# A change to a kernel

A Trainium2 kernel in Tile. Each change is traced through the code before it is run; then its result is given, and at the end why.

## The inputs

From the reference program:

~~~python
D_MODEL = 1024
BATCH = 1
SEQ = 256
DEPTH = 2
N_EVEN = (DEPTH + 1) // 2
N_ODD = DEPTH // 2
D_FF = 2816
EPS = 1e-6
ROPE_THETA = 500000.0
HEAD_DIM = 64
ROT_DIM = HEAD_DIM // 4
Q_BLOCK = 128
NEG = -1e30
BIG = 1e30
LRU_WIDTH = D_MODEL // 2
LRU_BLOCKS = 8
LRU_BLOCK_DIM = LRU_WIDTH // LRU_BLOCKS
CONV_WIDTH = 4
LRU_C = 8.0
MOBA_HEADS = (D_MODEL // 2) // HEAD_DIM
MOBA_WIDTH = MOBA_HEADS * HEAD_DIM
MOBA_BLOCK = 256
MOBA_TOPK = 3
IN0_WIDTH = 2 * LRU_WIDTH + 3 * MOBA_WIDTH
MIX0_WIDTH = LRU_WIDTH + MOBA_WIDTH
NSA_HEADS = D_MODEL // HEAD_DIM
NSA_KV_GROUPS = 2
NSA_HPG = NSA_HEADS // NSA_KV_GROUPS
CMP_LEN = 32
CMP_STRIDE = 16
SEL_BLOCK = 64
SEL_TOPK = 16
WINDOW = 512
CMP_HIDDEN = 128
NSA_QD = NSA_HEADS * HEAD_DIM
NSA_KVD = NSA_KV_GROUPS * HEAD_DIM
IN1_WIDTH = NSA_QD + 6 * NSA_KVD + 3 * NSA_HEADS
MIX1_WIDTH = NSA_QD
kernel_name = "hybrid_lru_moba_nsa_macaron_adaln"
_drawn_inputs = setup_inputs
def setup_inputs(seed: int = 0) -> dict:
    key = jax.random.key(seed)
    ks = jax.random.split(key, 24)
    f32 = jnp.float32
    D = D_MODEL
    def nrm(k, shape, s):
        return s * jax.random.normal(k, shape, f32)
    a8 = jax.random.uniform(ks[14], (N_EVEN, LRU_WIDTH), f32, 0.9, 0.999)
    sig = a8 ** (1.0 / LRU_C)
    return {
        "x": nrm(ks[0], (BATCH, SEQ, D), 1.0),
        "c": nrm(ks[1], (BATCH, D), 1.0),
        "mod_w": nrm(ks[2], (DEPTH, D, 9 * D), 0.5 * D ** -0.5),
        "mod_b": nrm(ks[3], (DEPTH, 9 * D), 0.02),
        "norm_g": 1.0 + nrm(ks[4], (DEPTH, 3, D), 0.05),
        "ffn_w1": nrm(ks[5], (DEPTH, 2, D, 2 * D_FF), D ** -0.5),
        "ffn_w2": nrm(ks[6], (DEPTH, 2, D_FF, D), D_FF ** -0.5),
        "mix0_in_w": nrm(ks[7], (N_EVEN, D, IN0_WIDTH), D ** -0.5),
        "lru_conv_w": nrm(ks[8], (N_EVEN, CONV_WIDTH, LRU_WIDTH), CONV_WIDTH ** -0.5),
        "lru_conv_b": nrm(ks[9], (N_EVEN, LRU_WIDTH), 0.02),
        "lru_wa": nrm(ks[10], (N_EVEN, LRU_BLOCKS, LRU_BLOCK_DIM, LRU_BLOCK_DIM), LRU_BLOCK_DIM ** -0.5),
        "lru_ba": nrm(ks[11], (N_EVEN, LRU_BLOCKS, LRU_BLOCK_DIM), 0.02),
        "lru_wx": nrm(ks[12], (N_EVEN, LRU_BLOCKS, LRU_BLOCK_DIM, LRU_BLOCK_DIM), LRU_BLOCK_DIM ** -0.5),
        "lru_bx": nrm(ks[13], (N_EVEN, LRU_BLOCKS, LRU_BLOCK_DIM), 0.02),
        "lru_lambda": jnp.log(sig) - jnp.log1p(-sig),
        "mix0_out_w": nrm(ks[15], (N_EVEN, MIX0_WIDTH, D), MIX0_WIDTH ** -0.5),
        "mix1_in_w": nrm(ks[16], (N_ODD, D, IN1_WIDTH), D ** -0.5),
        "cmp_pos": nrm(ks[17], (N_ODD, 2, CMP_LEN, HEAD_DIM), 0.1),
        "cmp_w1": nrm(ks[18], (N_ODD, 2, CMP_LEN * HEAD_DIM, CMP_HIDDEN), (CMP_LEN * HEAD_DIM) ** -0.5),
        "cmp_w2": nrm(ks[19], (N_ODD, 2, CMP_HIDDEN, HEAD_DIM), CMP_HIDDEN ** -0.5),
        "mix1_out_w": nrm(ks[20], (N_ODD, MIX1_WIDTH, D), MIX1_WIDTH ** -0.5),
        "final_norm_g": 1.0 + nrm(ks[21], (D,), 0.05),
    }
def setup_inputs(seed=0):
    import zlib
    import numpy as np
    out = dict(_drawn_inputs(seed))
    spreads = {}
    factors = {'norm_g': 2.819, 'lru_conv_b': 4.719, 'lru_ba': 8.0, 'lru_bx': 8.0, 'cmp_pos': 7.337}
    for name, (base, spread) in spreads.items():
        noise = np.random.default_rng([zlib.crc32(name.encode()), seed]).standard_normal(out[name].shape)
        drawn = base * np.exp(spread * noise) if base else spread * noise
        out[name] = __import__('jax').numpy.asarray(drawn.astype(out[name].dtype))
    for name, factor in factors.items():
        out[name] = (out[name] * factor).astype(out[name].dtype)
    return out
~~~

## The kernel

This version passes the check below. Parts that the changes do not touch are left out, as marked.

~~~python
from contextlib import ExitStack
import numpy as np
import concourse.bass as bass
import concourse.tile as tile
from concourse import mybir
from concourse._compat import with_exitstack
F32 = mybir.dt.float32
F32R = mybir.dt.float32r
BF16 = mybir.dt.bfloat16
ACTF = mybir.ActivationFunctionType
ALU = mybir.AluOpType
AX = mybir.AxisListType
P = 128
D = 1024
KD = 8
S = 256
# ... lines 17 to 22 left out
HEAD = 6
# ... lines 24 to 42 left out
class Stream:
# ... lines 44 to 51 left out
        self.split = {}
# ... lines 53 to 61 left out
    def step(self):
        nc = self.nc
        if self.ptr >= len(self.items):
            return False
        kind, i = self.items[self.ptr]
        raw = self.raw.pop(self.ptr)
        if kind == "w":
            pool, bufs = self.extra if i in range(SPL_BUFS, SPL_BUFS + XTRA) else (self.pool, SPL_BUFS)
            h = pool.tile([P, 1024], F32R, tag="wh", name="wh", bufs=bufs)
            l = pool.tile([P, 1024], F32R, tag="wl", name="wl", bufs=bufs)
            nc.scalar.activation(out=h, in_=raw, func=ACTF.Copy)
            n = 2 if i in self.halved else 1
            for o in range(0, 1024, 1024 // n):
                cols = slice(o, o + 1024 // n)
                nc.vector.tensor_tensor(out=l[:, cols], in0=raw[:, cols], in1=h.bitcast(F32)[:, cols],
                                        op=ALU.subtract)
            self.split[i] = (h, l)
        else:
            nc.vector.scalar_tensor_tensor(
                out=self.junk, in0=raw, scalar=1.0, in1=self.cond, op0=ALU.mult, op1=ALU.mult,
                accum_out=self.modraw[i // 8][:, i % 8:i % 8 + 1])
            self.done_m.add(i)
        self.ptr += 1
        self.issue()
        return True
    def need(self, i):
        while i not in self.split:
            assert self.step(), "stream blocked"
        return self.split[i]
    def need_m(self, i):
        while i not in self.done_m:
            assert self.step(), "stream blocked"
    def free(self, i):
        assert i == self.n_free
        del self.split[i]
        self.n_free += 1
@with_exitstack
def hybrid_trunk_kernel(ctx: ExitStack, tc: tile.TileContext, xT, c, wst, mst, prm_d, cst_d, wab_d, cw1_d, cw2_d,
                        out_d, n0, n1):
    nc = tc.nc
    V, A, PE, G = nc.vector, nc.scalar, nc.tensor, nc.gpsimd
    const = ctx.enter_context(tc.tile_pool(name="const", bufs=1))
# ... lines 104 to 110 stand in the diff
        banks4.close()
# ... lines 112 to 118 stand in the diff
        return psq["y"].tile([P, 512], F32, tag="y", name="y")
# ... lines 120 to 126 stand in the diff
        mm(out, a[0], b[0], start)
        mm(out, a[0], b[1], False)
        mm(out, a[1], b[0], False, stop)
    def move(out, in_):
        nc.sync.dma_start(out=out.bitcast(F32), in_=in_.bitcast(F32))
    def split(h, l, src):
        A.activation(out=h, in_=src, func=ACTF.Copy)
        V.tensor_tensor(out=l, in0=src, in1=h.bitcast(F32), op=ALU.subtract)
# ... lines 135 to 138 left out
    cond = const.tile([P, D], F32, name="cond")
    nc.sync.dma_start(out=cond[0:1], in_=c.partition_broadcast(1))
    x = const.tile([P, KD, S], F32, name="x")
# ... lines 142 to 152 left out
    HH = const.tile([P, KD, S + 2], F32R, name="HH")
    HL = const.tile([P, KD, S + 2], F32R, name="HL")
# ... lines 155 to 167 left out
    def preload(func, after):
        A.activation(out=dummy, in_=after, func=func, scale=0.0, bias=epst)
# ... lines 170 to 196 left out
    st = Stream(nc, wp, junk, cond, wst, mst, modraw, items, halved)
    nc.sync.dma_start(out=cst[:, 0:P], in_=cst_d[:, 0:P])
    st.issue()
    ident = C("ident")
    tri = C("tri")
# ... lines 202 to 207 left out
        V.tensor_scalar(out=mx, in0=lam, scalar1=-1.0, scalar2=0.0, op0=ALU.mult, op1=ALU.max)
        V.scalar_tensor_tensor(out=al, in0=lam, scalar=-1.0, in1=lam, op0=ALU.mult, op1=ALU.min)
        A.activation(out=y, in_=al, func=ACTF.Exp)
        V.tensor_scalar(out=z, in0=y, scalar1=2.0, scalar2=None, op0=ALU.add)
        V.reciprocal(out=z, in_=z)
        V.tensor_tensor(out=z, in0=z, in1=y, op=ALU.mult)
        V.tensor_tensor(out=z2, in0=z, in1=z, op=ALU.mult)
        V.tensor_scalar(out=po, in0=z2, scalar1=1.0 / 19.0, scalar2=1.0 / 17.0, op0=ALU.mult, op1=ALU.add)
# ... lines 216 to 218 left out
        V.tensor_tensor(out=po, in0=po, in1=z, op=ALU.mult)
        V.scalar_tensor_tensor(out=po, in0=po, scalar=2.0, in1=mx, op0=ALU.mult, op1=ALU.add)
        V.tensor_scalar(out=sp8, in0=po, scalar1=8.0, scalar2=None, op0=ALU.mult)
        V.tensor_scalar(out=nsp8, in0=po, scalar1=-8.0, scalar2=None, op0=ALU.mult)
    softplus()
    rows = [ps(), ps()]
# ... lines 225 to 227 left out
        A.activation(out=cond[:, o:o + D // 2], in_=rows[o // 512], func=ACTF.Silu)
# ... lines 229 to 236 left out
    def gain(l, i, k0=0, k1=KD):
# ... lines 238 to 294 left out
            rbs = tmp.tile([P, S], F32, tag="rbs", name="rbs", bufs=1)
            A.activation(out=rbs, in_=self.bank[:, S:2 * S], func=ACTF.Copy)
            return rbs
    def update(d, accs, gate):
        V.scalar_tensor_tensor(out=x[:, d], in0=accs[d // 2][:, d % 2 * S:d % 2 * S + S], scalar=gate[:, d:d + 1],
                               in1=x[:, d], op0=ALU.mult, op1=ALU.add)
    def transition(prev, amp, shift, p0, lag):
        steps, accs, gate, after = prev
# ... lines 303 to 306 left out
        banks = []
# ... lines 308 to 341 left out
        for _ in range(4):
# ... lines 343 to 351 left out
        rbs = sts.bcast()
# ... lines 353 to 357 left out
    def make_h(ks, rbs, amp, shift, hook=None):
        ts = {}
# ... lines 360 to 371 left out
    def ffn(name, l, i, prev):
        p0 = base[name]
# ... lines 374 to 377 left out
        accs = [None] * 4
# ... lines 379 to 403 left out
        if prev is None:
# ... lines 405 to 415 left out
            rbs = sts.bcast()
            amp = const.tile([P, 8], F32, name="amp00")
            shift = modv[0]
# ... lines 419 to 421 left out
            banks = [ps() for _ in range(4)] + [oa() for _ in range(HEAD - 4)]
            ready_q = 0
            for k in range(KD):
# ... lines 425 to 429 left out
                more = range(ready_q, min(2 * HEAD, 2 * k + 2))
# ... lines 431 to 448 left out
        else:
            amp, shift = params(l, i)
            parts = {}
            def load(j):
                ba, bb = banks[2 * j], banks[2 * j + 1]
# ... lines 454 to 456 left out
                V.tensor_tensor(out=ta, in0=ba[:, 0:S], in1=rbs, op=ALU.mult)
                A.activation(out=sab[:, 0:1], in_=ba[:, S:S + 1], func=ACTF.Copy)
                V.tensor_tensor(out=tb, in0=bb[:, 0:S], in1=rbs, op=ALU.mult)
                A.activation(out=sab[:, 1:2], in_=bb[:, S:S + 1], func=ACTF.Copy)
                s = pool.tile([P, S], F32, tag="s", name="s", bufs=2)
                A.activation(out=s, in_=ta, func=ACTF.Silu, bias=sab[:, 0:1])
                parts[j] = tb, sab, s
            def gated(j):
                tb, sab, s = parts.pop(j)
                g = pool.tile([P, S], F32, tag="g", name="g", bufs=2)
                V.scalar_tensor_tensor(out=g, in0=tb, scalar=sab[:, 1:2], in1=s, op0=ALU.add, op1=ALU.mult)
                gh = pool.tile([P, S], F32R, tag="gh", name="gh", bufs=HEAD)
                gl = pool.tile([P, S], F32R, tag="gl", name="gl", bufs=HEAD)
                A.activation(out=gh, in_=g, func=ACTF.Copy)
# ... lines 471 to 477 stand in the diff
                        preload(ACTF.Silu, rbs[:, 0:1])
                    if k == 4:
                        load(0)
                make_h(range(KD), rbs, amp, shift, hook)
                st.need(p0 + 6)
                load(1)
                st.need(p0 + 7)
                for f in [gated(j) for j in range(2)]:
                    f()
        for j in range(head, NFF):
            if prev is not None and j == head:
                bank = ob()
                for k in range(KD):
                    for half in range(2):
                        w1(j, half, k, bank)
                for h in "ab":
                    st.free(idx[h, j])
            else:
                bank = ps()
                for half in range(2):
                    for k in range(KD):
# ... lines 499 to 505 left out
            if j == NFF - 3:
                gate = gate_of(l, i)
                if (l, i) != (1, 2):
                    params(l + i // 2, (i + 1) % 3)
        def step(b):
            for d in (2 * b, 2 * b + 1):
                o_tile(NFF - 2, d)
                o_tile(NFF - 1, d)
            if b == 3:
                st.free(idx["o", NFF - 2])
                st.free(idx["o", NFF - 1])
                fp.__exit__(None, None, None)
        return [lambda b=b: step(b) for b in range(4)], accs, gate, gs[NFF - 1][0][:, 0:1].bitcast(F32)
    def attention(jobs, ap, filler):
        n = len(jobs)
        state = {}
        def scores(t):
            if jobs[t]["scores"] is None:
                return
            for n, parts in enumerate(jobs[t]["scores"]()):
                nm = ap.tile([P, 2], F32, tag="nm", name="nm", bufs=4)
                p = ap.tile([P, 3 * P], F32, tag="p", name="p", bufs=4)
                for s, o, w, c in ((parts[0], 0, P, 0), (parts[1], P, 2 * P, 1)):
                    V.tensor_tensor_reduce(p[:, o:o + w], s, tri[:, 2 * P - w:2 * P], -1.0, 3.0e38,
                                           ALU.add, ALU.min, nm[:, c:c + 1])
                sm = ap.tile([P, 2], F32, tag="sm", name="sm", bufs=4)
                state[t + n] = (nm, p, sm)
        def exps(t):
            nm, p, sm = state[t]
            for o, w, c in ((0, P, 0), (P, 2 * P, 1)):
                A.activation(out=p[:, o:o + w], in_=p[:, o:o + w], func=ACTF.Exp, scale=-1.0, bias=nm[:, c:c + 1],
                             accum_out=sm[:, c:c + 1])
        def norm(t):
            nm, p, sm = state[t]
            V.reciprocal(out=sm, in_=sm)
            if jobs[t]["gate"] is not None:
                V.tensor_tensor(out=sm, in0=sm, in1=jobs[t]["gate"], op=ALU.mult)
            for o, w, c in ((0, P, 0), (P, 2 * P, 1)):
                V.tensor_scalar(out=p[:, o:o + w], in0=p[:, o:o + w], scalar1=sm[:, c:c + 1], scalar2=None,
                                op0=ALU.mult)
        def trans(t):
            nm, p, sm = state.pop(t)
            pt = ps()
            for b in range(3):
                PE.transpose(pt[:, b * P:(b + 1) * P], p[:, b * P:(b + 1) * P], ident)
            th = ap.tile([P, 3 * P], F32, tag="pt", name="pt", bufs=3)
            if n > 16 and t % 6 == 0:
                V.tensor_copy(out=th, in_=pt[:, 0:3 * P])
            else:
                A.activation(out=th, in_=pt[:, 0:3 * P], func=ACTF.Copy)
            state[t] = th
        def pv(t):
            th = state.pop(t)
            jb = jobs[t]
            y = jb["y"]()
            mm(y[:, 0:S], jb["v"](0), th[:, 0:2 * P], jb["first"])
            mm(y[:, P:S], jb["v"](1), th[:, 2 * P:3 * P], False, jb["last"])
            if jb["done"] is not None:
                jb["done"]()
        for t in range(n + 4):
            if 0 <= t - 1 < n:
                exps(t - 1)
            if 0 <= t - 2 < n:
                norm(t - 2)
            if 0 <= t - 4 < n:
                pv(t - 4)
            if 0 <= t - 3 < n:
                trans(t - 3)
# ... lines 574 to 581 stand in the diff
        V.tensor_tensor(out=t1, in0=z, in1=C("ropec"), op=ALU.mult)
        V.tensor_tensor(out=t2, in0=rp[:, 0:S], in1=C("ropes"), op=ALU.mult)
        V.tensor_tensor(out=t1, in0=t1, in1=t2, op=ALU.add)
        return t1
    def gather(z, q):
        for e in range(2):
            nc.sync.dma_start(out=z[64 * e:64 * e + 64], in_=q[64 * e:64 * e + 16].rearrange("p i t -> p (i t)"))
    def scatter(q, z):
        for e in range(2):
            nc.sync.dma_start(out=q[64 * e:64 * e + 16].rearrange("p i t -> p (i t)"), in_=z[64 * e:64 * e + 64])
    def proj(idx, out, between=()):
        w = st.need(idx)
        for k in range(KD):
            mm3(out, at(w, k), hk(k), k == 0, k == KD - 1)
            if k < len(between):
                between[k]()
        st.free(idx)
    def proj2(i0, i1, o0, o1):
        w = [st.need(i0), st.need(i1)]
        for k in range(KD):
# ... lines 602 to 605 left out
    class OutProj:
# ... lines 607 to 619 left out
        def ready(self, k, src):
            self.y[k] = [self.pool.tile([P, S], F32R, tag=t, name=t, bufs=self.bufs) for t in ("yh", "yl")]
            split(*self.y[k], src)
            self.todo += [(k, d) for d in range(KD)]
        def some(self, n):
            while n > 0 and self.todo and self.todo[0][0] != KD - 1:
                self.one(*self.todo.pop(0))
                n -= 1
        def step(self, b):
            if b == 0:
                self.some(100)
            for d in (2 * b, 2 * b + 1):
                self.one(KD - 1, d)
    def mixer0(prev):
        amp, shift = params(0, 1)
        p0 = base["m0"]
        with in_order():
            qb, rbs = transition(prev, amp, shift, p0, 3)
            make_h(range(KD), rbs, amp, shift)
            st.need(p0 + 6)
        mp_ = tc.tile_pool(name="m0", bufs=1)
        mp = mp_.__enter__()
        op = OutProj(p0 + 20, mp, 6)
        qf = [mp.tile([P, 4, S], F32, name=f"qf{w}") for w in range(2)]
        vp = mp.tile([P, 2, 4, 192], F32, name="vp")
        G.memset(vp[:, :, :, 64:128], 0.0)
        with tc.tile_pool(name="lru", bufs=1) as lp:
            wab = lp.tile([P, 4, 2, P], F32, name="wab")
            nc.sync.dma_start(out=wab, in_=wab_d)
            xc = lp.tile([P, 4, S], F32, name="xc")
            rg = lp.tile([P, 4, S], F32, name="rg")
            ig = lp.tile([P, 4, S], F32, name="ig")
            aa = lp.tile([P, 4, S], F32, name="aa")
            th = lp.tile([P, 4, S], F32, name="th")
            sb = lp.tile([P, 4], F32, name="sb")
            z = [lp.tile([P, S], F32, name=f"z{w}") for w in range(2)]
            side = []
            def drain(budget):
                while side and budget > 0:
                    cost, f = side.pop(0)
# ... lines 660 to 666 stand in the diff
            def q_done(t):
                V.tensor_scalar(out=qf[0][:, t], in0=aa[:, t], scalar1=sb[:, t:t + 1], scalar2=0.125, op0=ALU.add,
                                op1=ALU.mult)
                if t == 3:
                    gather(z[0], qf[0])
            def conv(t, src):
                w = PR("cw")[:, 4 * t:4 * t + 4]
                A.activation(out=xc[:, t], in_=src, func=ACTF.Identity, scale=w[:, 3:4], bias=PR("cb")[:, t:t + 1])
                for s in (1, 2, 3):
                    V.scalar_tensor_tensor(out=xc[:, t, s:S], in0=src[:, 0:S - s], scalar=w[:, 3 - s:4 - s],
                                           in1=xc[:, t, s:S], op0=ALU.mult, op1=ALU.add)
            def gates(t):
                b = ob()
                mm(b[:, 0:S], wab[:, t, 0], xc[:, t], True, True)
                mm(b[:, S:2 * S], wab[:, t, 1], xc[:, t], False, True)
                A.activation(out=rg[:, t], in_=b[:, 0:S], func=ACTF.Sigmoid, bias=PR("ba")[:, t:t + 1])
                A.activation(out=ig[:, t], in_=b[:, S:2 * S], func=ACTF.Sigmoid, bias=PR("bx")[:, t:t + 1])
            def decay(t):
                A.activation(out=aa[:, t], in_=rg[:, t], func=ACTF.Exp, scale=nsp8[:, t:t + 1])
                A.activation(out=th[:, t], in_=rg[:, t], func=ACTF.Tanh, scale=sp8[:, t:t + 1])
# ... lines 687 to 752 left out
        jobs = []
        cur = {}
        for hd in range(8):
            i, e = hd // 2, hd % 2
            rows = slice(64 * e, 64 * e + 64)
            def ytile(i=i, e=e):
                if e == 0:
                    cur[i] = ybank()
                return cur[i]
            def done(i=i):
                b = cur.pop(i)
                op.ready(4 + i, b[:, 0:S])
            def scores(i=i, rows=rows):
                s = ps()
                q, k = qf[0][rows, i], qf[1][rows, i]
                mm(s[:, 0:P], q[:, 0:P], k[:, 0:P], True, True)
                mm(s[:, P:3 * P], q[:, P:2 * P], k, False, True)
                return [(s[:, 0:P], s[:, P:3 * P])]
# ... lines 771 to 773 left out
        def filler(t):
            op.some(5 if t < 6 else 4)
        banks_for("att0", 3, 1)
        attention(jobs, ap, filler)
        gate = gate_of(0, 1)
        params(0, 2)
        def step(b):
            op.step(b)
            if b == 3:
                ap_.__exit__(None, None, None)
                mp_.__exit__(None, None, None)
                banks_for("psp", 4, 0)
        return [lambda b=b: step(b) for b in range(4)], op.accs, gate, op.y[KD - 1][0][:, 0:1].bitcast(F32)
    def mixer1(prev):
        amp, shift = params(1, 1)
        p0 = base["m1"]
        with in_order():
            banks, rbs = transition(prev, amp, shift, p0, 3)
            make_h(range(KD), rbs, amp, shift)
            st.need(p0 + 6)
# ... lines 794 to 804 stand in the diff
        vb4 = mp.tile([P, 4, P], F32, name="vb4")
        pc = [mp.tile([P, 2 * P], F32, name=f"pc{w}") for w in range(2)]
        cw2 = mp.tile([P, 2, P], F32, name="cw2")
# ... lines 808 to 821 stand in the diff
            m = cp.tile([P, 4, S], F32, name="m")
            sb = cp.tile([P, 4], F32, name="sb")
            kc = cp.tile([P, 2, S], F32, name="kc")
            b0, b1 = oa(), oa()
            proj2(p0 + 4, p0 + 5, b0[:, 0:S], b1[:, 0:S])
            for q in range(4):
                V.tensor_tensor(out=m[:, q], in0=banks[q][:, 0:S], in1=rbs, op=ALU.mult)
# ... lines 829 to 872 stand in the diff
                pos = PR("pos")[:, 16 * w:16 * w + 16]
                for half in range(2):
                    rows = slice(64 * half, 64 * half + 64)
                    for g in range(2):
                        a = (kc if g == half else kx)[rows, w]
                        src = bass.AP(tensor=a.tensor, offset=a.offset + half,
                                      ap=[list(a.ap[0]), [2, 16], [16, 15]])
# ... lines 880 to 926 stand in the diff
                            in1=cm.unsqueeze(2).to_broadcast([P, 2, 8, 16]), op=ALU.add)
            nmx = ap.tile([P, 16], F32, tag="cnm", name="cnm", bufs=2)
            V.tensor_reduce(out=nmx, in_=sc16, axis=AX.X, op=ALU.max)
            V.tensor_tensor(out=sc16, in0=sc16, in1=nmx.unsqueeze(2).to_broadcast([P, 16, 16]), op=ALU.subtract)
            A.activation(out=sc, in_=sc, func=ACTF.Exp)
            sm = ap.tile([P, 16], F32, tag="csm", name="csm", bufs=2)
            V.tensor_reduce(out=sm, in_=sc16, axis=AX.X, op=ALU.add)
            V.reciprocal(out=sm, in_=sm)
            for t in range(2):
                v = sm[:, 8 * t:8 * t + 8].rearrange("p (i g) -> p i g", g=2)
                gt = gts[:, t].rearrange("p (g i c) -> p i g c", g=2, c=3)[:, 4 * w:4 * w + 4, :, 0]
                V.tensor_tensor(out=v, in0=v, in1=gt, op=ALU.mult)
# ... lines 939 to 1036 stand in the diff
    r = ffn("f10", 1, 0, r)
    r = mixer1(r)
    steps, accs, gate, after = ffn("f11", 1, 2, r)
    sts = Stats()
    with in_order():
        raw = [wp.tile([P, D], F32, tag="raw", name="raw", bufs=RAW_BUFS) for _ in range(4)]
        xg = [raw[d // 4][:, d % 4 * S:d % 4 * S + S] for d in range(KD)]
        o = raw[2:]
        pt = {}
        def scaled(d):
            V.tensor_scalar(out=xg[d], in0=x[:, d], scalar1=PR("fg")[:, d:d + 1], scalar2=None, op0=ALU.mult)
        def turned(d):
            for t in range(2):
                if d % 4 == 0:
                    pt[t, d // 4] = ps()
                c = d % 4 * P
                PE.transpose(pt[t, d // 4][:, c:c + P], xg[d][:, t * P:(t + 1) * P], ident)
        preload(ACTF.Sqrt, after)
# ... lines 1055 to 1076 left out
        for t, h in ((0, 0), (0, 1), (1, 0), (1, 1)):
            cols = slice(512 * h, 512 * h + 512)
# ... lines 1079 to 1083 left out
def _cols(w):
    n = w.shape[1] // P
    return w.reshape(KD, P, n, P).transpose(2, 1, 0, 3).reshape(n, P, KD * P)
# ... lines 1087 to 1123 left out
def _layout(i):
    f = {k: np.asarray(v) for k, v in i.items()}
    m0 = f["mix0_in_w"][0]
    xw, gw, qw, kw, vw = np.split(m0, 5, axis=1)
    p_m0 = list(_cols(qw)) + list(_cols(xw)) + list(_cols(kw))
    p_m0 += list(vw.reshape(4, 2, P, 512).transpose(0, 2, 1, 3).reshape(4, P, 1024))
    p_m0 += list(_cols(gw)) + list(f["mix0_out_w"][0].reshape(KD, P, D))
    m1 = f["mix1_in_w"][0]
    q, kc, vc, ks, vs, kw, vw, gl = np.split(m1, [1024 + 128 * n for n in range(7)], axis=1)
    q = q.reshape(D, 2, 8, 64).transpose(0, 2, 1, 3).reshape(D, D)
    tok = np.concatenate([vs, vw, gl], axis=1).reshape(KD, P, 304)
    tp = np.zeros((3, P, 1024), np.float32)
    for n in range(3):
        t = tok[3 * n:3 * n + 3]
# ... lines 1138 to 1144 stand in the diff
    prm = np.zeros((P, NPRM), np.float32)
    def put(name, a):
        o, n = PRM[name]
        prm[:, o:o + n] = a.reshape(P, n)
    put("ng", _percol(f["norm_g"]))
    put("fg", _percol(f["final_norm_g"]))
    put("mb", _percol(f["mod_b"]))
    put("cw", f["lru_conv_w"][0].reshape(4, 4, P).transpose(2, 1, 0))
# ... lines 1153 to 1156 left out
    put("pos", f["cmp_pos"][0].reshape(2, 16, 2, 64).transpose(2, 3, 0, 1))
    wab = np.zeros((P, 4, 2, P), np.float32)
    for n, name in enumerate(("lru_wa", "lru_wx")):
# ... lines 1160 to 1162 left out
    cw1 = f["cmp_w1"][0].reshape(2, 16, P, P).transpose(2, 0, 1, 3)
    cw2 = np.concatenate([f["cmp_w2"][0]] * 2, axis=2).transpose(1, 0, 2)
# ... lines 1165 to 1171 left out
def kernel(**inputs):
# ... lines 1173 to 1176 left out
    args = [nc.dram_tensor(k, a.shape, mybir.dt.from_np(a.dtype), kind="ExternalInput").ap()
            for k, a in arrays.items()]
    args.append(nc.dram_tensor("out", (S, D), F32, kind="ExternalOutput").ap())
# ... lines 1180 to 1183 left out
~~~

## The check

Each version is built for the chip and then run in the instruction-level simulator with its race detector on. The run must end, and the outputs must be finite and agree with the reference within bounds. A version can fail by a data race, a semaphore race, a deadlock, NaN or inf, wrong values, a read of memory that it has not written, or a refusal by the build. The simulator fills memory that was never written with NaN and refuses most reads of bytes that still belong to an earlier tile. Tile gives a tile its slot at its first write; tiles of one tag take their slots in the order in which the code first writes them, while other ready work may be reordered; a deadlock over slots is found when the kernel is built.

## Change 1, to the kernel above

~~~diff
--- before.py
+++ after.py
@@ -104,7 +104,8 @@
     wp = ctx.enter_context(tc.tile_pool(name="wp", bufs=1))
     tmp = ctx.enter_context(tc.tile_pool(name="tmp", bufs=2))
     accp = ctx.enter_context(tc.tile_pool(name="accp", bufs=2, space=bass.MemoryType.PSUM))
-    banks4 = ExitStack()
+    upper, banks4 = ExitStack(), ExitStack()
+    ctx.callback(upper.close)
     ctx.callback(banks4.close)
     psq = {}
     def banks_for(name, n, n_y):
@@ -112,7 +113,19 @@
         psq["ps"] = banks4.enter_context(tc.tile_pool(name=name, bufs=n, space=bass.MemoryType.PSUM))
         if n_y:
             psq["y"] = banks4.enter_context(tc.tile_pool(name=name + "y", bufs=n_y, space=bass.MemoryType.PSUM))
-    banks_for("psp", 4, 0)
+    def banks_std():
+        banks4.close()
+        upper.close()
+        psq["ob"] = upper.enter_context(tc.tile_pool(name="accq", bufs=2, space=bass.MemoryType.PSUM))
+        banks_for("psp", 4, 0)
+    def banks_att():
+        banks4.close()
+        upper.close()
+        pool = banks4.enter_context(tc.tile_pool(name="att", bufs=1, space=bass.MemoryType.PSUM))
+        def bank(tag, n):
+            return pool.tile([P, n, 512] if n > 1 else [P, 512], F32, tag=tag, name=tag)
+        return bank
+    banks_std()
     def ps():
         return psq["ps"].tile([P, 512], F32, tag="ps", name="ps")
     def ybank():
@@ -120,7 +133,7 @@
     def oa():
         return accp.tile([P, 512], F32, tag="oa", name="oa")
     def ob():
-        return accp.tile([P, 512], F32, tag="ob", name="ob")
+        return psq["ob"].tile([P, 512], F32, tag="ob", name="ob")
     def mm(out, lhsT, rhs, start, stop=False):
         PE.matmul(out, lhsT, rhs, start=start, stop=stop, skip_group_check=True)
     def mm3(out, a, b, start, stop=False):
@@ -471,7 +484,7 @@
                 gs[j] = (gh, gl)
                 return lambda: V.tensor_tensor(out=gl, in0=g, in1=gh.bitcast(F32), op=ALU.subtract)
             with in_order():
-                banks, rbs = transition(prev, amp, shift, p0, 3 if i == 0 else 4)
+                banks, rbs = transition(prev, amp, shift, p0, 3 if i == 0 else 4 - 2 * l)
                 pool = fp.__enter__()
                 def hook(k):
                     if k == 2:
@@ -574,8 +587,7 @@
             if t < n:
                 scores(t)
             filler(t)
-    def rope(z, ap):
-        rp = ob()
+    def rope(z, ap, rp):
         mm(rp[:, 0:S], C("rot"), z, True, True)
         t1 = ap.tile([P, S], F32, tag="rp1", name="rp1", bufs=1)
         t2 = ap.tile([P, S], F32, tag="rp2", name="rp2", bufs=1)
@@ -660,7 +672,7 @@
                     f()
                     budget -= cost
             def unrope(w):
-                scatter(qf[w], rope(z[w], lp))
+                scatter(qf[w], rope(z[w], lp, ob()))
             def q_part(t):
                 V.tensor_tensor(out=aa[:, t], in0=qb[t][:, 0:S], in1=rbs, op=ALU.mult)
                 V.tensor_copy(out=sb[:, t:t + 1], in_=qb[t][:, S:S + 1])
@@ -794,11 +806,9 @@
         mp_ = tc.tile_pool(name="m1", bufs=1)
         mp = mp_.__enter__()
         qf = [mp.tile([P, 4, S], F32, name=f"nqf{w}") for w in range(2)]
+        qr = [mp.tile([P, 4, S], F32, name=f"nqr{w}") for w in range(2)]
         kf = mp.tile([P, 2, S], F32, name="kf")
-        kh = mp.tile([P, 2, 2, S], F32R, name="kh")
-        kl = mp.tile([P, 2, 2, S], F32R, name="kl")
-        vp = mp.tile([P, 2, 2, 192], F32, name="nvp")
-        G.memset(vp[:, :, :, 64:128], 0.0)
+        vp = mp.tile([P, 2, 2, P], F32, name="nvp")
         gts = mp.tile([P, 2, 48], F32, name="gts")
         kbd = mp.tile([P, 32], F32, name="kbd")
         G.memset(kbd, 0.0)
@@ -808,14 +818,22 @@
         zk = mp.tile([P, S], F32, name="zk")
         zq = [mp.tile([P, S], F32, name=f"zq{w}") for w in range(2)]
         hid = [mp.tile([P, 2, 16], F32, name=f"hid{w}") for w in range(2)]
+        identb = mp.tile([P, P], BF16, name="identb")
+        maskb = mp.tile([P, 2, P], BF16, name="maskb")
         for w in range(2):
             G.memset(hid[w], 0.0)
         G.memset(zk, 0.0)
         nc.sync.dma_start(out=cw2, in_=cw2_d)
         def do_q(i, b):
-            A.activation(out=qf[i // 4][:, i % 4], in_=b, func=ACTF.Copy, scale=0.125)
+            w = i // 4
+            A.activation(out=qf[w][:, i % 4], in_=b, func=ACTF.Copy, scale=-0.125)
             if i % 4 == 3:
-                gather(zq[i // 4], qf[i // 4])
+                gather(zq[w], qf[w])
+                for e in range(2):
+                    rows = slice(64 * e + 16, 64 * e + 64)
+                    nc.sync.dma_start(out=qr[w][rows], in_=qf[w][rows])
+        def rope_q(w, pool, bank):
+            scatter(qr[w], rope(zq[w], pool, bank))
         with tc.tile_pool(name="cmp", bufs=1) as cp:
             cw1 = cp.tile([P, 2, 16, P], F32, name="cw1")
             nc.sync.dma_start(out=cw1, in_=cw1_d)
@@ -829,44 +847,24 @@
                 V.tensor_copy(out=sb[:, q:q + 1], in_=banks[q][:, S:S + 1])
                 A.activation(out=kc[:, q] if q < 2 else kf[:, q - 2], in_=m[:, q], func=ACTF.Identity,
                              bias=sb[:, q:q + 1])
-            kx = cp.tile([P, 2, S], F32, name="kx")
-            for g in range(2):
-                nc.sync.dma_start(out=kx[64 - 64 * g:128 - 64 * g], in_=kc[64 * g:64 * g + 64])
             for w in range(2):
                 for g in range(2):
                     r = 64 * g + w
                     nc.sync.dma_start(out=zk[r:r + 61:4], in_=kf[64 * g:64 * g + 16, w])
+            kx = cp.tile([P, 2, S], F32, name="kx")
+            for g in range(2):
+                nc.sync.dma_start(out=kx[64 - 64 * g:128 - 64 * g], in_=kc[64 * g:64 * g + 64])
             do_q(0, b0[:, 0:S])
             do_q(1, b1[:, 0:S])
-            vb = [ps(), ps()]
-            for q in range(3):
-                wh, wl = st.need(p0 + 6 + q)
-                for k in range(3 * q, min(3 * q + 3, KD)):
-                    sl = slice((k - 3 * q) * 304, (k - 3 * q) * 304 + 304)
-                    for t in range(2):
-                        ts = slice(t * P, (t + 1) * P)
-                        o = vb[t][:, 0:304]
-                        mm(o, HH[:, k, ts], wh[:, sl], k == 0)
-                        mm(o, HH[:, k, ts], wl[:, sl], False)
-                        mm(o, HL[:, k, ts], wh[:, sl], False, k == KD - 1)
-                st.free(p0 + 6 + q)
-            for t in range(2):
-                A.activation(out=gts[:, t], in_=vb[t][:, 256:304], func=ACTF.Sigmoid)
-                src = vb[t][:, 0:256].rearrange("p (a e d) -> p a e d", a=2, e=2)
-                dv = vp[:, t].rearrange("p a (b d) -> p a b d", b=3)[:, :, 0:3:2, :]
-                A.activation(out=dv, in_=src, func=ACTF.Copy)
-            preload(ACTF.Gelu_apprx_tanh, gts[:, 1, 0:1])
-            zr = rope(zk, cp)
+            zr = rope(zk, cp, ob())
             for w in range(2):
                 for g in range(2):
                     r = 64 * g + w
                     nc.sync.dma_start(out=kf[64 * g:64 * g + 16, w], in_=zr[r:r + 61:4])
-            for g in range(2):
-                a, b = slice(64 * g, 64 * g + 64), slice(64 - 64 * g, 128 - 64 * g)
-                A.activation(out=kh[a, g], in_=kf[a], func=ACTF.Copy)
-                A.activation(out=kh[b, g], in_=kf[a], func=ACTF.Copy)
-                V.tensor_tensor(out=kl[a, g], in0=kf[a], in1=kh[a, g].bitcast(F32), op=ALU.subtract)
-                V.tensor_tensor(out=kl[b, g], in0=kf[a], in1=kh[a, g].bitcast(F32), op=ALU.subtract)
+            for i in (2, 3):
+                b = oa()
+                proj(p0 + 4 + i, b[:, 0:S])
+                do_q(i, b[:, 0:S])
             x2 = []
             for w in range(2):
                 t = cp.tile([P, 16, 2, 15], F32, name=f"x2{w}")
@@ -880,47 +878,50 @@
                         V.tensor_tensor(out=t[rows, :, g, :], in0=src,
                                         in1=pos[rows].unsqueeze(2).to_broadcast([64, 16, 15]), op=ALU.add)
                 x2.append(t)
+            A.activation(out=identb, in_=ident, func=ACTF.Copy)
+            A.activation(out=maskb, in_=tri[:, P:2 * P].unsqueeze(1).to_broadcast([P, 2, P]), func=ACTF.Copy,
+                         scale=-1.0)
             hb = [ps(), ps()]
             def hidden(w, q):
                 o = hb[w][:, 0:32].rearrange("p (g c) -> p g c", g=2)[:, :, 0:15]
                 for n in (2 * q, 2 * q + 1):
                     mm(o, cw1[:, w, n], x2[w][:, n], n == 0, n == 15)
+            vb = [ps(), ps()]
+            for q in range(3):
+                wh, wl = st.need(p0 + 8 + q)
+                for k in range(3 * q, min(3 * q + 3, KD)):
+                    sl = slice((k - 3 * q) * 304, (k - 3 * q) * 304 + 304)
+                    for t in range(2):
+                        ts = slice(t * P, (t + 1) * P)
+                        o = vb[t][:, 0:304]
+                        mm(o, HH[:, k, ts], wh[:, sl], k == 0)
+                        mm(o, HH[:, k, ts], wl[:, sl], False)
+                        mm(o, HL[:, k, ts], wh[:, sl], False, k == KD - 1)
+                    hidden(k // 4, 2 * (k % 4))
+                    hidden(k // 4, 2 * (k % 4) + 1)
+                st.free(p0 + 8 + q)
+                if q == 0:
+                    rope_q(0, cp, ob())
+            for t in range(2):
+                A.activation(out=gts[:, t], in_=vb[t][:, 256:304], func=ACTF.Sigmoid)
+                A.activation(out=vp[:, t].rearrange("p a d -> p (a d)"), in_=vb[t][:, 0:256], func=ACTF.Copy)
+            preload(ACTF.Gelu_apprx_tanh, gts[:, 1, 0:1])
             for w in range(2):
-                b = oa()
-                proj(p0 + 9 + w, b[:, 0:S], [lambda w=w, q=q: hidden(w, q) for q in range(8)])
-                do_q(2 + w, b[:, 0:S])
                 o = hb[w][:, 0:32].rearrange("p (g c) -> p g c", g=2)[:, :, 0:15]
                 A.activation(out=hid[w][:, :, 0:15], in_=o, func=ACTF.Gelu_apprx_tanh)
             preload(ACTF.Exp, hid[1][:, 0, 0:1])
         ap_ = tc.tile_pool(name="att1", bufs=2)
         ap = ap_.__enter__()
-        qs = [ap.tile([P, 2, 4, S], F32R, name=f"qs{w}", bufs=1) for w in range(2)]
-        def stack_q(w, i0, i1):
-            for g in range(2):
-                a, b = slice(64 * g, 64 * g + 64), slice(64 - 64 * g, 128 - 64 * g)
-                src, hi = qf[w][a, i0:i1], qs[w][a, g, i0:i1]
-                A.activation(out=hi, in_=src, func=ACTF.Copy)
-                V.tensor_tensor(out=qs[w][b, g, i0:i1], in0=src, in1=hi.bitcast(F32), op=ALU.subtract)
-        def rope_q(w):
-            zr = rope(zq[w], ap)
-            zs = [ap.tile([P, S], F32R, tag=t, name=t, bufs=1) for t in ("zh", "zl")]
-            split(*zs, zr)
-            return zs
-        def place_q(w, zs):
-            for e in range(2):
-                for n in range(2):
-                    r = 64 * (e ^ n)
-                    move(qs[w][r:r + 16, e].rearrange("p i t -> p (i t)"), zs[n][64 * e:64 * e + 64])
         scb = {}
-        def cmp_scores(i):
+        def cmp_scores(i, bank=None):
             w = i // 4
-            if i % 4 == 0:
-                scb[w] = ob()
+            if bank is not None:
+                scb[w] = bank
             for t in range(2):
                 c = t * P + 32 * (i % 4)
                 mm(scb[w][:, c:c + 32], qf[w][:, i % 4, t * P:(t + 1) * P], kbd, i % 4 == 0 and t == 0, i % 4 == 3)
         def cmp_soft(w):
-            sc = ap.tile([P, 2, 8, 16], F32, tag="sc", name="sc", bufs=2)
+            sc = ap.tile([P, 2, 8, 16], F32, tag="sc", name="sc", bufs=1)
             sc16 = sc.rearrange("p t h c -> p (t h) c")
             cm = C("cmask").rearrange("p (t c) -> p t c", t=2)
             V.tensor_tensor(out=sc, in0=scb[w][:, 0:2 * P].rearrange("p (t h c) -> p t h c", t=2, h=8),
@@ -939,98 +940,170 @@
             V.tensor_scalar(out=sm[:, 0:8], in0=sm[:, 0:8], scalar1=C("valid")[:, 0:1], scalar2=None, op0=ALU.mult)
             V.tensor_tensor(out=sc16, in0=sc16, in1=sm.unsqueeze(2).to_broadcast([P, 16, 16]), op=ALU.mult)
             return sc
-        def cmp_trans(w, sc):
-            pt = ps()
+        def cmp_trans(w, sc, bank):
             scf = sc.rearrange("p t h c -> p (t h c)")
             for t in range(2):
-                PE.transpose(pt[:, t * P:t * P + P], scf[:, t * P:t * P + P], ident)
-            A.activation(out=pc[w], in_=pt[:, 0:2 * P], func=ACTF.Copy)
-        zs = rope_q(0)
-        stack_q(0, 0, 2)
-        stack_q(0, 2, 4)
-        place_q(0, zs)
-        b = oa()
-        proj(p0 + 11, b[:, 0:S])
-        do_q(4, b[:, 0:S])
+                PE.transpose(bank[:, t * P:t * P + P], scf[:, t * P:t * P + P], ident)
+            A.activation(out=pc[w], in_=bank[:, 0:2 * P], func=ACTF.Copy)
         bk = ps()
         mm(bk[:, 0:32], cw2[:, 0], hid[0].rearrange("p g c -> p (g c)"), True, True)
         for g in range(2):
             rows, cols = slice(64 * g, 64 * g + 64), slice(16 * g, 16 * g + 16)
-            A.activation(out=kbd[rows, cols], in_=bk[rows, cols], func=ACTF.Copy)
+            A.activation(out=kbd[rows, cols], in_=bk[rows, cols], func=ACTF.Copy, scale=-1.0)
         hid4 = ap.tile([P, 4, 32], F32, name="hid4", bufs=1)
         V.tensor_copy(out=hid4, in_=hid[1].rearrange("p g c -> p (g c)").unsqueeze(1).to_broadcast([P, 4, 32]))
-        b = oa()
-        proj(p0 + 12, b[:, 0:S])
-        do_q(5, b[:, 0:S])
-        for i in range(4):
+        cmp_scores(0, ob())
+        for i in range(1, 4):
             cmp_scores(i)
-        sc0 = cmp_soft(0)
         bv = ps()
         mm(bv[:, 0:P], hid4.rearrange("p a c -> p (a c)"), cw2[:, 1], True, True)
         V.tensor_tensor(out=vb4, in0=bv[:, 0:P].unsqueeze(1).to_broadcast([P, 4, P]),
                         in1=C("vsel").rearrange("p (a d) -> p a d", a=4), op=ALU.mult)
-        b = oa()
-        proj(p0 + 13, b[:, 0:S])
-        do_q(6, b[:, 0:S])
+        sc0 = cmp_soft(0)
+        att = banks_att()
         late = {}
-        def q7(k):
+        def q_step(i, k):
             if k == 0:
                 late["b"] = oa()
-                late["w"] = st.need(p0 + 14)
+                late["w"] = st.need(p0 + 7 + i)
+                st.need(p0 + 8 + i)
             b = late["b"][:, 0:S]
             mm3(b, at(late["w"], k), hk(k), k == 0, k == KD - 1)
             if k == KD - 1:
-                st.free(p0 + 14)
-                do_q(7, b)
+                st.free(p0 + 7 + i)
+                do_q(i, b)
         def soft1():
             late["sc"] = cmp_soft(1)
-        todo = [lambda k=k: q7(k) for k in range(KD)] + [lambda: cmp_trans(0, sc0)]
-        todo += [lambda i=i: cmp_scores(i) for i in range(4, 8)] + [lambda: None] * 6
-        todo += [lambda: late.update(z=rope_q(1)), lambda: stack_q(1, 0, 2), lambda: stack_q(1, 2, 4), lambda: place_q(1, late["z"]), soft1, lambda: None, lambda: None, lambda: cmp_trans(1, late["sc"])]
-        op = OutProj(p0 + 15, ap, 3)
-        jobs = []
-        cur = {}
-        for i in range(8):
+        def cmp1():
+            b = oa()
+            for i in range(4, 8):
+                cmp_scores(i, b if i == 4 else None)
+        y, accs = {}, [None] * 4
+        wo = p0 + 15
+        PIECES = [(0, 0), (1, 0), (0, 1), (1, 1), (2, 0), (2, 1), (3, 0), (3, 1)]
+        def out_step(b, k):
+            i = PIECES.index((b, k // 4))
+            w = st.need(wo + i)
+            if accs[b] is None:
+                accs[b] = oa() if b < 2 else ob()
+            for d in range(2):
+                c = k % 4 * 256 + d * P
+                mm3(accs[b][:, d * S:d * S + S], (w[0][:, c:c + P], w[1][:, c:c + P]), y[k], k == 0 and d == 0,
+                    k == KD - 1)
+            if k % 4 == 3:
+                st.free(wo + i)
+        todo = [(1, None, lambda i=i, k=k: q_step(i, k)) for i in range(4, 8) for k in range(KD)]
+        todo += [(1, None, lambda: rope_q(1, ap, oa())), (2, None, cmp1), (0, None, soft1)]
+        outs = [(2, k, lambda b=b, k=k: out_step(b, k)) for k0 in (0, 4) for k in range(k0, k0 + 4) for b in range(2)]
+        todo += [(1, None, lambda: cmp_trans(1, late["sc"], oa()))] + outs
+        def filler(n):
+            while todo and n > 0 and (todo[0][1] is None or todo[0][1] in y):
+                cost, _, f = todo.pop(0)
+                f()
+                n -= cost
+        def scores(u, t):
+            s = att("s%d" % t, 2)
+            q = qr[u // 4][:, u % 4, t * P:(t + 1) * P]
+            for g in range(2):
+                rows = slice(64 * g, 64 * g + 64)
+                o = s[:, g, 0:2 * P * (t + 1)].rearrange("p (b k) -> p b k", b=2)
+                if t == 0:
+                    mm(o, q[rows], kf[rows, :, 0:P], True)
+                else:
+                    mm(s[:, g], q[rows], kf[rows].rearrange("p b k -> p (b k)"), True)
+            for g in range(2):
+                o = s[:, g, 0:2 * P * (t + 1)].rearrange("p (b k) -> p b k", b=2)[:, :, t * P:(t + 1) * P]
+                mm(o, identb, maskb, False, True)
+            return s
+        units = [{} for _ in range(KD)]
+        def score(u, t):
+            s = units[u]["s", t] = scores(u, t)
+            nm = units[u]["nm", t] = ap.tile([P, 2, 2], F32, tag=f"nm{t}", name="nm", bufs=2)
+            V.tensor_reduce(out=nm, in_=s[:, :, 0:2 * P * (t + 1)].rearrange("p g (b k) -> p g b k", b=2), axis=AX.X,
+                            op=ALU.min)
+        def exps(u, t):
+            s, nm = units[u].pop(("s", t)), units[u].pop(("nm", t))
+            if t == 0:
+                units[u]["sm"] = ap.tile([P, 2, 2, 2], F32, tag="sm", name="sm", bufs=2)
+            n = P * (t + 1)
+            p = units[u]["p", t] = ap.tile([P, 4, n], F32, tag=f"p{t}", name="p", bufs=2)
             for g in range(2):
                 for br in range(2):
-                    first, last = g == 0 and br == 0, g == 1 and br == 1
-                    def ytile(i=i, first=first):
-                        if first:
-                            cur[i] = ybank()
-                        return cur[i]
-                    def done(i=i):
-                        b = cur.pop(i)
-                        mm(b[:, 0:S], vb4[:, i % 4], pc[i // 4], False, True)
-                        op.ready(i, b[:, 0:S])
-                    def scores(i=i, g=g):
-                        s0, s1 = ps(), ps()
-                        q = qs[i // 4][:, g, i % 4]
-                        for n, k in enumerate((kh, kl)):
-                            mm(s0[:, 0:2 * P].rearrange("p (b t) -> p b t", b=2), q[:, 0:P], k[:, g, :, 0:P],
-                               n == 0, n == 1)
-                            mm(s1, q[:, P:2 * P], k[:, g].rearrange("p b t -> p (b t)"), n == 0, n == 1)
-                        return [(s0[:, b * P:(b + 1) * P], s1[:, b * S:(b + 1) * S]) for b in range(2)]
-                    hd = 8 * g + i
-                    jobs.append(dict(scores=scores if br == 0 else None,
-                                     v=lambda kt, br=br, g=g: vp[:, kt, br, 64 * g:64 * g + P],
-                                     y=ytile, first=first, last=False, gate=gts[:, :, 3 * hd + 1 + br],
-                                     done=done if last else None))
-        def filler(t):
-            for _ in range(2):
-                if todo:
-                    todo.pop(0)()
-            op.some(1 if t < 30 else 4)
-        banks_for("att1", 3, 1)
-        attention(jobs, ap, filler)
+                    A.activation(out=p[:, 2 * g + br], in_=s[:, g, br * n:br * n + n], func=ACTF.Exp, scale=-1.0,
+                                 bias=nm[:, g, br:br + 1], accum_out=units[u]["sm"][:, t, g, br:br + 1])
+        def weights(u):
+            sm = units[u]["sm"]
+            V.reciprocal(out=sm, in_=sm)
+            for t in range(2):
+                gt = gts[:, t].rearrange("p (g i c) -> p g i c", g=2, c=3)[:, :, u, 1:3]
+                V.tensor_tensor(out=sm[:, t], in0=sm[:, t], in1=gt, op=ALU.mult)
+        def norm(u, t):
+            p, n = units[u]["p", t], P * (t + 1)
+            sm = units[u]["sm"][:, t].rearrange("p g b -> p (g b)")
+            V.tensor_tensor(out=p, in0=p, in1=sm.unsqueeze(2).to_broadcast([P, 4, n]), op=ALU.mult)
+        def turn(u, part):
+            if part == 0:
+                units[u]["th"] = ap.tile([P, 4, 3, P], F32, tag="th", name="th", bufs=1)
+            p = units[u]["p", min(part, 1)]
+            o = P if part == 2 else 0
+            pt = att("pt", 1)
+            for c in range(4):
+                PE.transpose(pt[:, c * P:(c + 1) * P], p[:, c, o:o + P], ident)
+            src = pt.rearrange("p (c t) -> p c t", c=4)
+            if part == 0:
+                A.activation(out=units[u]["th"][:, :, part], in_=src, func=ACTF.Copy)
+            else:
+                V.tensor_copy(out=units[u]["th"][:, :, part], in_=src)
+        def values(u):
+            th, b = units[u]["th"], att("y", 1)
+            mm(b[:, 0:S], vb4[:, u % 4], pc[u // 4], True)
+            for br in range(2):
+                for kt in range(2):
+                    for g in range(2):
+                        rows = slice(64 * g, 64 * g + 64)
+                        rhs = th[:, 2 * g + br, 0:2].rearrange("p a t -> p (a t)") if kt == 0 else th[:, 2 * g + br, 2]
+                        mm(b[rows, kt * P:S], vp[:, kt, br, rows], rhs, False, br == 1 and kt == 1)
+            yy = [ap.tile([P, S], F32R, tag=t, name=t, bufs=KD) for t in ("yh", "yl")]
+            split(*yy, b[:, 0:S])
+            y[u] = yy
+            units[u].clear()
+        score(0, 0)
+        exps(0, 0)
+        score(0, 1)
+        cmp_trans(0, sc0, att("pt", 1))
+        filler(8)
+        for u in range(KD):
+            more = 1 if u < 3 else 0
+            exps(u, 1)
+            if u + 1 < KD:
+                score(u + 1, 0)
+            filler(3 + more)
+            weights(u)
+            norm(u, 0)
+            if u + 1 < KD:
+                exps(u + 1, 0)
+                score(u + 1, 1)
+            turn(u, 0)
+            filler(2 + more)
+            norm(u, 1)
+            turn(u, 1)
+            turn(u, 2)
+            filler(3 + more)
+            values(u)
         gate = gate_of(1, 1)
         params(1, 2)
+        banks_std()
         def step(b):
-            op.step(b)
+            if b == 0:
+                filler(100)
+                assert not todo
+            if b > 1:
+                for k in range(KD):
+                    out_step(b, k)
             if b == 3:
                 ap_.__exit__(None, None, None)
                 mp_.__exit__(None, None, None)
-                banks_for("psp", 4, 0)
-        return [lambda b=b: step(b) for b in range(4)], op.accs, gate, op.y[KD - 1][0][:, 0:1].bitcast(F32)
+        return [lambda b=b: step(b) for b in range(4)], accs, gate, y[KD - 1][0][:, 0:1].bitcast(F32)
     r = ffn("f00", 0, 0, None)
     r = mixer0(r)
     r = ffn("f01", 0, 2, r)
@@ -1138,7 +1211,9 @@
         tp[n, :, :304 * len(t)] = t.transpose(1, 0, 2).reshape(P, -1)
     ow = f["mix1_out_w"][0].reshape(2, 8, 64, D).transpose(1, 0, 2, 3).reshape(D, D)
     qt = list(_cols(q))
-    p_m1 = [_cols(kc)[0], _cols(vc)[0], _cols(ks)[0], _cols(kw)[0]] + qt[:2] + list(tp) + qt[2:] + list(ow.reshape(KD, P, D))
+    p_m1 = [_cols(kc)[0], _cols(vc)[0], _cols(ks)[0], _cols(kw)[0]] + qt[:4] + list(tp) + qt[4:]
+    ow = ow.reshape(2, 4, P, 4, 256).transpose(0, 3, 2, 1, 4).reshape(2, 4, P, D)
+    p_m1 += [ow[h, b] for b, h in ((0, 0), (1, 0), (0, 1), (1, 1), (2, 0), (2, 1), (3, 0), (3, 1))]
     w1, w2 = f["ffn_w1"], f["ffn_w2"]
     pieces = (_ffn_pieces(w1[0, 0], w2[0, 0], HEAD) + p_m0 + _ffn_pieces(w1[0, 1], w2[0, 1], 2)
               + _ffn_pieces(w1[1, 0], w2[1, 0], 2) + p_m1 + _ffn_pieces(w1[1, 1], w2[1, 1], 2))
~~~

### Trace

1. Diff in order:
 - PSUM pools: `oa` stays in `accp` (2 banks). `ob` moves to `accq` (2), `psp` has 4, and a new `att` pool holds s0, s1, pt and y.
 - `ffn`: lag becomes `4 - 2 * l` when i is 2.
 - `rope` takes its bank as an argument.
 - `mixer1` tiles: `qr`, `identb` and `maskb` are added, `kh`, `kl` and `qs` go, and `vp` becomes [P,2,2,128].
 - `do_q`: scale -0.125, plus copies of rows 16 to 63.
 - The `cmp` part is reordered, with `hidden` interleaved among the token projections.
 - Compressed scores take `kbd` with scale -1.
 - The attention loop is rewritten into units with a `todo` filler.
 - `out_step` replaces `OutProj`; `_layout` reorders `p_m1`.

2. Do the banks fit? Standard: oa 2 + ob 2 + psp 4 = 8. Attention: s0 is [P,2,512] fp32, 2 banks; s1 2; pt 1; y 1; with oa 2 that is 8. `banks_att` closes `banks4` and then `upper`, the reverse of opening. At exit, `banks4.close` is the later callback and runs first. `scb[0]`, `bk` and `bv` sit in pools that close, but `cmp_soft(0)` and the `vb4` product are written before `att = banks_att()`, and `sc0` is SBUF. Exactly eight each time.

3. Does any code call `ps()` or `ob()` while their pools are closed? Between `banks_att` and `banks_std` the printed calls are `oa()` in `q_step`, `rope_q(1, ap, oa())`, `cmp1`, `cmp_trans(1, ..., oa())` and `accs[0..1]`. `ob()` for b = 2, 3 is called only in `step`, after `banks_std()`. The bodies of `gate_of` and `params` are left out, so nothing is charged to them.

4. Do weight indices match? New `p_m1`: kc, vc, ks, kw at 0-3, q0-q3 at 4-7, tokens 8-10, q4-q7 at 11-14, output 15-22. The reads are `proj2(p0 + 4, p0 + 5)`, `proj(p0 + 4 + i)` giving 6 and 7, `need(p0 + 8 + q)`, and `need(p0 + 7 + i)` giving 11 to 14. The total is 23 as before. `free` asserts order: outputs at k=3 free 15 then 16, at k=7 free 17 then 18, then step 2 frees 19, 20 and step 3 frees 21, 22. `PIECES` equals the order appended in `_layout`. Inside a piece, column `k % 4 * 256 + d * P` agrees with the transpose to [h, b, p, k, 256].

5. Is `qr` complete before `scores`? Rows 16 to 63 of each half come from the DMA in `do_q`; rows 0 to 15 come from `scatter(qr[w], ...)`. For w=0 both are written in the `cmp` part, after q3 was projected. For w=1, 32 `q_step` items and the rope must precede `score(4, 0)`, written in trip u=3. Budgets: 8 first, then 4+3+4 in each of trips 0, 1, 2, so 41 at least against 33 needed. In trip 2, 30 are used at its start; the first filler does q items 31 and 32, rope and `cmp1`; the second does `soft1`, `cmp_trans(1)` and an output item. `pc[1]` therefore exists before `values(4)`. The producers precede their readers and Tile tracks the dependencies.

6. Is the sign change consistent? qf is -0.125 q, and `kbd` has -1, so the compressed scores keep their sign. In the main scores s = -score, and `maskb` is minus the causal part of `tri`, so it adds a large positive value. `ALU.min` gives -max; `exp(-s + nm)` is exp(score - max). The mask passes through `identb` as a bf16 matmul: 0 times a finite value is 0, and its rounding does not matter where the weight vanishes. Masked columns `t*P:(t+1)*P` of each branch are the diagonal block.

7. Accumulation bits in s: the two score matmuls start with `True` on partitions 64g and write `s[:, 0]` and `s[:, 1]`, separate banks. They are different row tiles, which the Trainium skill's PSUM page forbids in one bank at once; the separate banks close that. The mask matmul then adds without start on columns whose bits the score matmul set. In t=0, 2P columns are written and 2P are reduced; in t=1, 512 of each. No unwritten column is read.

8. Accumulation in y: `mm(b[:, 0:S], vb4..., True)` covers all 128 partitions and 256 columns. The eight following matmuls have K=128 and write 64 output partitions at 0 or 64. They are column tiles; the PSUM page lets different column tiles share a bank, and the bits are per quadrant, so each half adds to its own sum. `th[:, c, 0:2]` gives key tile 0 for 256 queries, `th[:, c, 2]` key tile 1 for queries 128 to 255. `turn` writes parts 0, 1, 2 with those meanings, c = 2g + br. The causal gap is right.

9. Slot cycles in `att`: s0 of u+1 is first written after `exps(u, 0)`, s1 of u+1 after `exps(u, 1)`. pt is read after each four transposes. th (bufs=1) is rewritten in `turn(u+1, 0)`, after `values(u)`. `sm` and p have two slots and at most two units live. yh and yl have eight slots for eight units. In oa, two slots rotate: `cmp1` is read by `soft1`, the transpose bank is copied, and then accs 0 and 1 occupy both. No later oa request occurs inside the loop.

10. The `cmp` banks: hb takes two ps slots and vb two, four in all. `hidden(k // 4, ...)` runs w=0 on k 0 to 3 with pieces 0 to 15, then w=1 likewise; n==0 starts each. Since hb[1] is in its own bank, its start clears nothing of hb[0].

11. SBUF: the m1 pool loses kh and kl (8 KiB) and 1 KiB of vp, and gains qr (8 KiB) and 0.75 KiB. The att1 pool loses qs (16 KiB), old p and pt (10.5 KiB), zh and zl (2 KiB) and 1 KiB of sc; it gains p0, p1 and th (18 KiB) and 10 KiB more y. Both shrink slightly.

12. Can the shorter lag block? With lag 2, the next ffn may ask for its first pieces while output pieces 19 to 22 are still to be freed by steps 2 and 3. The earlier psp pool reopened only at b == 3; now `banks_std()` precedes the steps, so PSUM no longer stands in the way. Whether enough `wh`/`wl` slots exist depends on `SPL_BUFS` and on the body of `transition`; both are left out. This stays open, with no printed line making a cycle.

13. Weighing: banks, indices, signs, accumulation and filler budgets all close. The riskiest new access is the row-tiled score pair, closed by `mm(s[:, g], ...)` giving each g its own bank. The remaining doubt is a weight-slot deadlock at the lag of 2. The forecast is a pass.

Verdict before the run: it passes the check (chance of passing: 72 in 100).

### Result

The version passed the check. It also gave the right result on a Trainium2 chip.

## Why change 1 passed

A near version read memory that it had not written, or went out of bounds:

~~~text
RuntimeError: Attempt to read data for sbuf tensor nqr1_8993 (id: 1333) accessed memory that's potentially conflicting with
  - gh_8550 (line 396, id: 1265)
  - gh_8655 (line 396, id: 1280)
~~~

From that version to this one:

~~~diff
--- before.py
+++ after.py
@@ -1072,10 +1072,11 @@
         score(0, 1)
         cmp_trans(0, sc0, att("pt", 1))
-        filler(6)
+        filler(8)
         for u in range(KD):
+            more = 1 if u < 3 else 0
             exps(u, 1)
             if u + 1 < KD:
                 score(u + 1, 0)
-            filler(3)
+            filler(3 + more)
             weights(u)
             norm(u, 0)
@@ -1084,9 +1085,9 @@
                 score(u + 1, 1)
             turn(u, 0)
-            filler(2)
+            filler(2 + more)
             norm(u, 1)
             turn(u, 1)
             turn(u, 2)
-            filler(3)
+            filler(3 + more)
             values(u)
         gate = gate_of(1, 1)
~~~

The easiest place to break is the first read of `qr[1]`. `score(4, 0)` is written in trip u=3, just after `exps(3, 1)`. `qr[1]` is filled only by two things in the `todo` list: `do_q(7, b)`, whose `if i % 4 == 3` branch copies rows 16 to 63 of each half, and `rope_q(1, ap, oa())`, which scatters the other 16. The list holds 4 × 8 = 32 `q_step` items of cost 1, then the rope at cost 1, so 33 units must be spent before that read is written.

This version offers `filler(8)` and then 4 + 3 + 4 in each of trips 0, 1 and 2: 8 + 33 = 41. The near version offered 6 + 3 × (3 + 2 + 3) = 30. That reaches only the sixth step of i=7, so neither `do_q(7, b)` nor the rope had been written, and all of `qr[1]` was unwritten.

The message agrees: it names `nqr1`, in bytes that conflict with the earlier `gh` tiles. The differing lines are `filler(8)` and the `+ more` terms. The deciding rule comes from the message and the check: a tile must be written in code order before it is read, since Tile's dependencies cannot order a read after a writer that comes later in the code.

The trace in hindsight. Step 5 decided it: its count of 41 against 33, with 30 spent when trip 2 begins, recounts correctly, and it is the count the near version misses with 30. Step 13 names the row-tiled score pair as riskiest, while the near run failed at `qr[1]`, which step 5 had closed. Step 6 takes the form of `tri` from left-out lines; step 12 left `SPL_BUFS` and `transition` open. The pass settles step 12's doubt: no weight-slot deadlock at a lag of 2. The chip result was also right.

To carry over. When producers are moved into a budgeted filler list, add up the cost of every item up to the last writer of a tile and compare it with the budget spent before that tile's first read in code order.
